# A change to a kernel

A Trainium2 kernel in raw Bass. Each change is traced through the code before it is run; then its result is given, and at the end why.

## The inputs

From the reference program:

~~~python
D_MODEL = 1024
BATCH = 1
SEQ = 256
DEPTH = 2
GRID_W = 64
CTX_LEN = 256
D_INNER = 2 * D_MODEL
SSD_WIDTH = D_INNER // 2
SSD_HEAD_DIM = 64
SSD_HEADS = SSD_WIDTH // SSD_HEAD_DIM
SSD_GROUPS = 2
SSD_STATE = 128
SSD_TAPS = 5
SSD_CHUNK = 128
CONF_WIDTH = D_INNER // 4
CONF_TAPS = 31
SC_WIDTH = D_INNER // 4
SC_TAPS = 3
D_FF = 2816
N_MOD = 9
MACARON_WEIGHT = 0.5
EPS = 1e-6
GN = SSD_GROUPS * SSD_STATE
XBC_WIDTH = SSD_WIDTH + 2 * GN
SSD_IN = XBC_WIDTH + 2 * SSD_HEADS
IN_WIDTH = SSD_IN + SSD_WIDTH + 2 * CONF_WIDTH + 3 * SC_WIDTH
kernel_name = "hybrid_ssd_conformer_shortconv_dit_block"
_drawn_inputs = setup_inputs
def setup_inputs(seed: int = 0) -> dict:
    key = jax.random.key(seed)
    ks = iter(jax.random.split(key, 32))
    nrm = lambda shape, s: jax.random.normal(next(ks), shape, jnp.float32) * s
    L = DEPTH
    dt0 = jnp.exp(jax.random.uniform(next(ks), (L, 2, SSD_HEADS), jnp.float32, np.log(1e-3), np.log(1e-1)))
    return {
        'x': nrm((BATCH, SEQ, D_MODEL), 1.0),
        'c': nrm((BATCH, D_MODEL), 1.0),
        'ctx': nrm((BATCH, CTX_LEN, D_MODEL), 1.0),
        'c_ctx': nrm((D_MODEL,), 1.0),
        'w_mod': nrm((L, D_MODEL, N_MOD * D_MODEL), D_MODEL ** -0.5),
        'b_mod': nrm((L, N_MOD * D_MODEL), 0.02),
        'norm_pre': 1.0 + nrm((L, 3, D_MODEL), 0.05),
        'norm_post': 1.0 + nrm((L, 3, D_MODEL), 0.05),
        'ffn_w_gate': nrm((L, 2, D_MODEL, D_FF), D_MODEL ** -0.5),
        'ffn_w_up': nrm((L, 2, D_MODEL, D_FF), D_MODEL ** -0.5),
        'ffn_w_down': nrm((L, 2, D_FF, D_MODEL), D_FF ** -0.5),
        'w_in': nrm((L, D_MODEL, IN_WIDTH), D_MODEL ** -0.5),
        'ssd_conv_w': nrm((L, SSD_TAPS, XBC_WIDTH), SSD_TAPS ** -0.5),
        'ssd_conv_b': nrm((L, XBC_WIDTH), 0.02),
        'ssd_dt_bias': dt0 + jnp.log(-jnp.expm1(-dt0)),
        'ssd_a_log': jnp.log(jax.random.uniform(next(ks), (L, 2, SSD_HEADS), jnp.float32, 1.0, 16.0)),
        'ssd_d': 1.0 + nrm((L, SSD_HEADS), 0.1),
        'ssd_norm': 1.0 + nrm((L, SSD_WIDTH), 0.05),
        'conf_conv_w': nrm((L, CONF_TAPS, CONF_WIDTH), CONF_TAPS ** -0.5),
        'conf_conv_b': nrm((L, CONF_WIDTH), 0.02),
        'conf_ln_g': 1.0 + nrm((L, CONF_WIDTH), 0.05),
        'conf_ln_b': nrm((L, CONF_WIDTH), 0.02),
        'sc_conv_w': nrm((L, SC_TAPS, SC_WIDTH), SC_TAPS ** -0.5),
        'sc_conv_b': nrm((L, SC_WIDTH), 0.02),
        'w_out': nrm((L, D_INNER, D_MODEL), D_INNER ** -0.5),
    }
def setup_inputs(seed=0):
    import zlib
    import numpy as np
    out = dict(_drawn_inputs(seed))
    spreads = {}
    factors = {'ssd_conv_b': 7.398,
     'ssd_d': 6.263,
     'ssd_norm': 3.129,
     'conf_conv_b': 8.0,
     'conf_ln_g': 5.852,
     'conf_ln_b': 35.163,
     'sc_conv_b': 7.854,
     'ctx': 4.19}
    for name, (base, spread) in spreads.items():
        noise = np.random.default_rng([zlib.crc32(name.encode()), seed]).standard_normal(out[name].shape)
        drawn = base * np.exp(spread * noise) if base else spread * noise
        out[name] = jnp.asarray(drawn.astype(out[name].dtype))
    for name, factor in factors.items():
        out[name] = (out[name] * factor).astype(out[name].dtype)
    return out
~~~

## The kernel

This version passes the check below. Parts that the changes do not touch are left out, as marked.

~~~python
from contextlib import ExitStack
import concourse.bass as bass
from concourse import mybir
F32 = mybir.dt.float32
F32R = mybir.dt.float32r
ALU = mybir.AluOpType
ACT = mybir.ActivationFunctionType
P = 128
CTX = 256
TOK = 512
TT = TOK // P
GRID = 64
EPS = 1e-6
FULL = (0, TOK)
LATENT = (CTX, TOK - CTX)
class Signal:
    def __init__(self, sem):
        self.sem, self.base, self.count = sem, 0, 0
    def inc(self, n=1):
        self.count += n
        return self.sem
    def at(self, k):
        return k + self.base if not isinstance(k, int) or k > 0 else self.base
    def landed(self, k):
        return 16 * k + self.base
    def own(self, but=0):
        return self.count - but
# ... lines 28 to 34 left out
def r32(ap):
    return ap.bitcast(F32)
def panel_src(w, k0, kn, c0):
    return w[k0 * P:(k0 + kn) * P, bass.ds(c0, 2 * P)].rearrange("(k p) n -> p k n", p=P)
# ... lines 39 to 43 left out
    ins = K.nc.scalar.activation(K.wh[:, half, 0:kn, :], K.raw[:, slot, 0:kn, half * P:half * P + P],
                                 ACT.Copy)
# ... lines 46 to 48 left out
    ins = K.nc.vector.tensor_tensor(K.wl[:, half, 0:kn, :], K.raw[:, slot, 0:kn, half * P:half * P + P],
                                    r32(K.wh[:, half, 0:kn, :]), ALU.subtract)
    ins.then_inc(K.lo_done.inc(), 1)
def weight_hi_parts(K, act, panel_k, slot, half, nth):
    act.wait_ge(K.raw_full[slot].sem, K.raw_full[slot].landed(panel_k))
    act.wait_ge(K.half_done.sem, K.half_done.at(nth - 1))
    for done, k in ((K.hi_first, slice(0, 4)), (K.hi_done, slice(4, 8))):
        ins = K.nc.scalar.activation(K.wh[:, half, k, :], K.raw[:, slot, k, half * P:half * P + P], ACT.Copy)
        ins.then_inc(done.inc(), 1)
def weight_lo_pool(K, pool, slot, half, kn, nth):
    for high, count, done, k in ((K.hi_first, nth - 1, K.lo_first, slice(0, 4)), (K.hi_done, nth + 1, K.lo_pool, slice(4, 8))):
        pool.wait_ge(high.sem, high.at(count))
        ins = K.nc.gpsimd.tensor_tensor(K.wl[:, half, k, :], K.raw[:, slot, k, half * P:half * P + P],
                                        r32(K.wh[:, half, k, :]), ALU.subtract)
        ins.then_inc(done.inc(), 1)
def split_ahead_act(K, act, halves=(0, 1)):
    act.wait_ge(K.raw_full[0].sem, K.raw_full[0].own())
    act.wait_ge(K.half_done.sem, K.half_done.own())
    for half in halves:
        ins = K.nc.scalar.activation(K.wh[:, half, :, :], K.raw[:, 0, :, half * P:half * P + P], ACT.Copy)
        ins.then_inc(K.hi_done.inc(), 1)
def split_ahead_dve(K, dve, halves=(0, 1)):
    for half in halves:
        dve.wait_ge(K.hi_done.sem, K.hi_done.own(1 - half))
        ins = K.nc.vector.tensor_tensor(K.wl[:, half, :, :], K.raw[:, 0, :, half * P:half * P + P],
                                        r32(K.wh[:, half, :, :]), ALU.subtract)
        ins.then_inc(K.lo_done.inc(), 1)
def product_half(K, pe, bank, half, kn, xh, xl, tok, first, last, nth, ready=None, after_k=None, low=None,
                 done="half"):
# ... lines 78 to 87 left out
        ins = K.nc.tensor.matmul(bank[:, 0:tn], K.wl[:, half, k, :], h, start=False, stop=last and k == kn - 1)
# ... lines 89 to 92 left out
def product_first_pair(K, pe, banks, uh, ul, tok):
# ... lines 94 to 97 left out
    for step in range(8 + behind):
        for half, k in ((0, step), (1, step - behind)):
# ... lines 100 to 103 left out
            K.nc.tensor.matmul(bank[:, 0:tn], K.wh[:, half, k, :], h, start=k == 0, stop=False)
            K.nc.tensor.matmul(bank[:, 0:tn], K.wh[:, half, k, :], l, start=False, stop=False)
# ... lines 106 to 114 stand in the diff
    if panel == first and group:
        pe.wait_ge(K.mod_row.sem, K.mod_row.at(group))
    n = panel - first
    row, region = 2 * (n % GROUP_ROWS), n // GROUP_ROWS
    for k in range(8):
        tile = COL * (k % 4)
        cond = K.cond[:, COL - 2 + COL * k - row:2 * COL - 2 + COL * k - row]
        out = K.bank[4][tile:tile + COL, region * 2 * P:(region + 1) * 2 * P]
        ins = K.nc.tensor.matmul(out, cond, raw[:, k, :], start=n == 0 and k < 4, stop=True, skip_group_check=True)
    ins.then_inc(K.mod_mm.inc(), 1)
def mod_rows_dve(K, dve, panel, panels, group):
    dve.wait_ge(K.mod_mm.sem, K.mod_mm.at(panel + 1))
# ... lines 127 to 139 stand in the diff
        turned = K.bank[bank][:, region * 2 * COL:(region + 1) * 2 * COL].rearrange("p (t j s) -> p t j s", t=2, s=2)[:, :, 0:n, :]
        f = q + 2 * region * GROUP_ROWS
        out = K.mod[:, layer, f:f + 2 * n, :].rearrange("p (j t) s -> p t j s", t=2)
        bias = K.par[:, layer, 0, f:f + 2 * n].rearrange("p (j t) -> p t j", t=2)
        for t in range(2):
            ins = K.nc.vector.tensor_tensor(out[:, t], turned[:, t], bias[:, t].unsqueeze(2).to_broadcast([P, n, 2]), ALU.add)
    ins.then_inc(K.mod_evac.inc(), 1)
# ... lines 147 to 149 left out
        ins = K.nc.tensor.matmul(K.bank[5 - s][:, t:t + 1], src[:, a + t * P:a + t * P + P], K.ones[:, 0:1],
                                 start=first and t == 0, stop=last, skip_group_check=True)
    ins.then_inc(K.stat_done[s].inc(), 1)
def pair_sums_dve(K, dve, squares, tok, i, nth):
    a, b = squares[:, 2 * i, 0:tok[1]], squares[:, 2 * i + 1, 0:tok[1]]
    dve.wait_ge(K.square_ready[0].sem, K.square_ready[0].at(8 * nth + 2 * i + 2))
    K.nc.vector.tensor_tensor(a, a, b, ALU.add).then_inc(K.pair_ready[0].inc(), 1)
# ... lines 157 to 163 left out
    ins = K.nc.scalar.activation(K.ms[:, 2 * s:2 * s + n], K.bank[5 - s][:, 0:n], ACT.Sqrt, scale=1.0 / width, bias=K.eps[:, 0:1])
# ... lines 165 to 171 left out
def rstd_pe(K, pe, tn, nth, s, bank_tokens=TOK):
    pe.wait_ge(K.rstd_ready[s].sem, K.rstd_ready[s].at(nth))
    for t in range(tn // P):
        bank, at = K.bank[6 + s + t * P // bank_tokens], t * P % bank_tokens
        ins = K.nc.tensor.matmul(bank[:, at:at + P], K.rstd[:, 2 * s + t:2 * s + t + 1].to_broadcast([P, P]), K.ident[:, :],
                                 start=True, stop=True)
# ... lines 178 to 180 left out
def prenorm_act(K, act, layer, which, tok, un_buf, uh):
    t0 = tok[0]
    for j in range(8):
        un = un_buf[:, j % 2, :]
        act.wait_ge(K.un_ready.sem, K.un_ready.at(j + 1))
        for s, a in streams(tok):
            ins = K.nc.scalar.activation(uh[:, j, t0 + a:t0 + a + CTX], un[:, a:a + CTX], ACT.Identity,
                                         bias=K.mod[:, layer, 24 * which + j, s:s + 1])
        ins.then_inc(K.uh_ready.inc(), 1)
def pre_gain_dve(K, dve, layer, which):
    nc = K.nc
    scale = K.mod[:, layer, 8 * (3 * which + 1):8 * (3 * which + 2), :]
    dve.wait_ge(K.mod_evac.sem, K.mod_evac.own())
    nc.vector.tensor_scalar(K.gain[:, :, :], scale, 1.0, None, ALU.add).then_inc(K.dve_step.inc(), 1)
    dve.wait_ge(K.dve_step.sem, K.dve_step.own())
    g = K.par[:, layer, 0, 72 + 8 * which:80 + 8 * which].unsqueeze(2).to_broadcast([P, 8, 2])
    nc.vector.tensor_tensor(K.gain[:, :, :], K.gain[:, :, :], g, ALU.mult).then_inc(K.dve_step.inc(), 1)
def prenorm_dve(K, dve, layer, which, tok, un_buf, uh, ul):
    t0 = tok[0]
    nc = K.nc
    def normed(j):
        dve.wait_ge(K.ul_ready.sem, K.ul_ready.own())
# ... lines 203 to 216 left out
def post_gain_dve(K, dve, layer, which, weight):
# ... lines 218 to 221 left out
    dve.wait_ge(K.dve_step.sem, K.dve_step.own())
    g = K.par[:, layer, 0, 96 + 8 * which:104 + 8 * which].unsqueeze(2).to_broadcast([P, 8, 2])
    nc.vector.tensor_tensor(K.pgain[:, :, :], K.pgain[:, :, :], g, ALU.mult).then_inc(K.pgain_ready.inc(), 1)
def post_tile_act(K, act, bank, j, tok, y, part=None, added=0):
# ... lines 226 to 232 left out
        ins = K.nc.scalar.activation(y[:, j, a:a + CTX], bank[:, a - a0:a - a0 + CTX], ACT.Copy, scale=K.pgain[:, j, s:s + 1])
    ins.then_inc(K.y_ready.inc(), 1)
def post_tile_dve(K, dve, at, ready, added):
# ... lines 236 to 239 left out
    total, more = K.sq[:, 0, a:a + n], K.sq[:, 1, a:a + n]
    K.nc.vector.tensor_tensor(total, total, more, ALU.add).then_inc(K.sq_added.inc(), 1)
POOL_TILES = (0, 1, 3, 4, 6)
OWN_TILES = (2, 5, 7)
SQUARE_ORDER = (0, 2, 1, 3, 5, 4, 6, 7)
def residual_tile_dve(K, dve, i, s, a, j, tok, y):
    t0 = tok[0] + a
    own = y[:, j, a:a + CTX]
    if j in POOL_TILES:
        K.nc.vector.tensor_tensor(own, own, K.bank[6 + s][:, 0:CTX], ALU.mult).then_inc(K.yr_ready.inc(), 1)
        return
    n = OWN_TILES.index(j)
    part = K.bank[2 - 2 * i + n // 2][:, n % 2 * CTX:n % 2 * CTX + CTX]
    K.nc.vector.tensor_tensor(part, own, K.bank[6 + s][:, 0:CTX], ALU.mult).then_inc(K.yb_ready.inc(), 1)
    dve.wait_ge(K.yb_ready.sem, K.yb_ready.at(3 * i + n + 1))
    ins = K.nc.vector.tensor_tensor(K.res[:, j, t0:t0 + CTX], K.res[:, j, t0:t0 + CTX], part, ALU.add)
# ... lines 256 to 269 left out
    ins = K.nc.scalar.activation(y[:, j, a:a + CTX], K.res[:, j, t0:t0 + CTX], ACT.Square)
    ins.then_inc(K.square_ready[s].inc(), 1)
def warm_pe(K, n, bank=4):
    for _ in range(n):
        K.nc.tensor.matmul(K.bank[bank][:, 0:2 * P], K.ident[:, :], K.tri[:, :, :].rearrange("p d n -> p (d n)"), start=True, stop=True)
class OutProduct:
    def __init__(self, K, w, parts, order, xh, xl, tok, xtok, y, halves, panels, before, next_norm, gain, mods=0,
                 mod_h=0, mod_layer=0, mod_q=0):
        self.K, self.w, self.parts, self.xh, self.xl, self.tok, self.xtok, self.y = K, w, parts, xh, xl, tok, xtok, y
        self.order = order
        self.halves, self.panels = halves, panels
        self.streams = streams(tok)
        self.sums = [before.get(s, (0, 0, 0))[0] for s in range(2)]
        self.norms = [before.get(s, (0, 0, 0))[1] for s in range(2)]
        self.squares = [before.get(s, (0, 0, 0))[2] for s in range(2)]
# ... lines 285 to 290 stand in the diff
        self.last = [p == max(q for q in range(len(order)) if order[q][0] == order[p][0]) for p in range(len(order))]
    def src(self, p):
        pair, part = self.order[p]
        return panel_src(self.w, self.kstart[part], self.parts[part], 2 * P * pair), self.parts[part]
# ... lines 295 to 302 stand in the diff
                src, kn = following[p + 2 - self.n_panels]
# ... lines 304 to 306 left out
            load_panel(K, sp, p % 2, src, kn)
    def pe(self, pe, bank_free, before, ready):
        K, n = self.K, 0
        ends = self.streams[-1]
        def part(half, i, nth, first, last, after_k=None):
# ... lines 312 to 314 left out
            k0, kn = self.kstart[part_no], self.parts[part_no]
# ... lines 316 to 318 left out
        for p, (pair, part_no) in enumerate(self.order):
            k0 = self.kstart[part_no]
            for half in range(2):
                j = 2 * pair + half
                if pair < 3:
# ... lines 324 to 328 left out
                    product_half(K, pe, K.bank[2 * (pair % 2) + half], half, self.parts[part_no], lambda k: self.xh(k0 + k),
                                 lambda k: self.xl(k0 + k), self.xtok, self.first[p], self.last[p], self.halves + n,
                                 ready.get(n))
# ... lines 332 to 346 stand in the diff
            part(half, 0, nth + half, False, True)
        if len(self.streams) == 2:
            def sums_after(k):
                if k == 4:
                    self.sums_pe(pe, 0)
# ... lines 352 to 356 left out
            if self.mods:
                pe.wait_ge(K.mod_evac.sem, K.mod_evac.own())
# ... lines 359 to 375 left out
        K, (s, a) = self.K, self.streams[i]
# ... lines 377 to 382 left out
        K, (s, a) = self.K, self.streams[i]
# ... lines 384 to 386 left out
    def act(self, act, skip=0):
        K = self.K
        for n in range(2 * self.n_panels + 2):
# ... lines 390 to 396 stand in the diff
                act.wait_ge(K.half_done.sem, K.half_done.at(self.halves + n - 1))
                post_tile_act(K, act, K.bank[2 * (j // 2 % 2) + j % 2], j, self.tok, self.y, None, j - 1 if j >= 2 else 0)
        def tile(i, half):
            last_stream = i == len(self.streams) - 1
            done, count = (K.half_done, self.halves + 2 * self.n_panels - 1 + half) if last_stream else (K.part_done, 1 + half)
            act.wait_ge(done.sem, done.at(count))
# ... lines 403 to 432 left out
    def dve(self, dve, skip=0):
        K = self.K
        for n in range(2 * self.n_panels + 2):
            p, half = n // 2, n % 2
            if skip <= n < 2 * self.n_panels:
                weight_lo(K, dve, p % 2, half, self.parts[self.order[p][1]], self.halves + n)
# ... lines 439 to 456 stand in the diff
            s = self.streams[i][0]
            rstd_dve(K, dve, CTX, self.norms[s] + norm, s)
        def residual(i, begin, end):
            s, a = self.streams[i]
            if begin == 0:
# ... lines 462 to 465 left out
        def pair(i, n):
            s, a = self.streams[i]
            dve.wait_ge(K.square_ready[s].sem, K.square_ready[s].at(self.squares[s] + 2 * n + 2))
            total, more = (self.y[:, j, a:a + CTX] for j in SQUARE_ORDER[2 * n:2 * n + 2])
            K.nc.vector.tensor_tensor(total, total, more, ALU.add).then_inc(K.pair_ready[s].inc(), 1)
# ... lines 471 to 502 left out
def feed_forward(K, layer, which, tok, mod_layer, mod_q, mods_loop, mods_down, following, next_norm):
# ... lines 504 to 506 left out
    w_mod = K.w_mod[mod_layer] if mod_layer is not None else None
    t0, tn = tok
    FT = K.d_ff // P
    pairs = FT // 2
# ... lines 511 to 517 stand in the diff
            hf = under.enter_context(nc.sbuf_tensor("hf" + tag, [P, FT, tn], F32))
        hl = mem.enter_context(nc.sbuf_tensor("hl" + tag, [P, FT, tn], F32R))
        with ExitStack() as up_mem:
# ... lines 521 to 527 stand in the diff
                         lambda dve: post_gain_dve(K, dve, layer, which, 0.5), mods_down, 4 * pairs if mods_loop else 0, mod_layer,
                         mod_q + (4 * pairs if mods_loop else 0))
        store = None if next_norm else Store(K, mem)
        block = mem.enter_context(nc.Block(no_gpsimd_drain=True))
        @block.sync
        def _(sp):
# ... lines 534 to 549 stand in the diff
            out.sp(sp, following)
            if store:
                store.sp(sp)
        @block.tensor
        def _(pe):
            def trip(i, first):
                for half in range(4):
                    if half % 2 == 0:
                        pe.wait_ge((K.silu_done, K.prod_done)[half // 2].sem, (K.silu_done, K.prod_done)[half // 2].at(2 * i))
# ... lines 559 to 570 stand in the diff
                if late and i == 4:
                    late.pe(pe)
            def bank_free(pair):
                read = (K.silu_done, K.prod_done)[pair]
                pe.wait_ge(read.sem, read.at(FT))
            def hidden_there(n):
                if n in (0, 4):
                    pe.wait_ge(K.hl_done.sem, K.hl_done.at(16 if n == 0 else FT))
            out.pe(pe, bank_free, hidden_there, {})
            if store:
# ... lines 581 to 586 stand in the diff
            prenorm_act(K, act, layer, which, tok, sil, uh)
            def hidden_hi(f):
                act.wait_ge(K.prod_done.sem, K.prod_done.at(f + 1))
                ins = nc.scalar.activation(hh[:, f, :], hf[:, f, :], ACT.Copy)
                ins.then_inc(K.hh_done.inc(), 1)
# ... lines 592 to 621 left out
        def _(dve):
            prenorm_dve(K, dve, layer, which, tok, sil, uh, ul)
            def product(i, j):
                dve.wait_ge(K.silu_done.sem, K.silu_done.at(2 * i + j + 1))
# ... lines 626 to 648 stand in the diff
                trip(i, False, False)
                if late and i == 5:
# ... lines 651 to 657 stand in the diff
class ScanPlan:
    def __init__(self, last):
        self.seqs = (0, 1)
        self.with_y = {0: not last, 1: True}
        self.states = {0: [(0, 0), (1, 0), (1, 1), (0, 1)], 1: [(0, 0), (1, 1)]}
        self.lo_on_dve = tuple(range(SCAN_AT + 1, SCAN_AT + 9))
# ... lines 664 to 668 left out
    def low_parts(self, K, n):
        if n < 2 or n in self.lo_on_dve:
            return self.low_there(K, n), None
        count = n + 1 - len([i for i in range(n + 1) if i < 2 or i in self.lo_on_dve])
        return (K.lo_first.sem, K.lo_first.at(count)), (K.lo_pool.sem, K.lo_pool.at(count))
    def unit(self, n):
# ... lines 675 to 678 left out
        steps, at = [], 0
# ... lines 680 to 686 left out
    def prev(seq, c, d):
        first = c == 0 if d == 0 else c == 1
# ... lines 689 to 705 left out
NH = len(HALVES)
# ... lines 707 to 726 left out
def mix_in(K, M, layer, last, following):
    nc = K.nc
    plan = ScanPlan(last)
    part = LATENT if last else FULL
    p0, pn = part
    steps_per_half = 2 if last else 4
    with ExitStack() as mem:
        def sb(name, shape, dt=F32):
            return mem.enter_context(nc.sbuf_tensor(f"{name}_{layer}", shape, dt))
# ... lines 736 to 741 left out
        with ExitStack() as early:
            def sb_early(name, shape, dt=F32):
                return early.enter_context(nc.sbuf_tensor(f"{name}_{layer}", shape, dt))
# ... lines 745 to 767 left out
        cum_rows = nc.dram_tensor(f"cum_rows_{layer}", [P, P], F32).ap()
# ... lines 769 to 771 left out
        par = K.par[:, layer]
# ... lines 773 to 1310 left out
HEADS, HD, GH = 16, 64, 8
MIX_ORDER = [(0, 1), (1, 1), (0, 0), (1, 0), (2, 0), (2, 1), (3, 0), (3, 1)]
def mix_out(K, M, layer, last, following):
# ... lines 1314 to 1316 left out
    with ExitStack() as mem:
        def sb(name, shape, dt=F32):
            return mem.enter_context(nc.sbuf_tensor(f"{name}_{layer}", shape, dt))
# ... lines 1320 to 1359 left out
        def _(dve):
            def normed(j):
                z = M.xbc[:, j, t0:t0 + tn]
                nc.vector.tensor_tensor(z, z, K.bank[6][:, 0:tn], ALU.mult).then_inc(K.yn_ready.inc(), 1)
# ... lines 1364 to 1386 left out
def mixer(K, layer, last, following):
    nc = K.nc
    M = Kern()
    with ExitStack() as mem:
        def sb(name, shape, dt=F32):
            return mem.enter_context(nc.sbuf_tensor(f"{name}_{layer}", shape, dt))
# ... lines 1393 to 1398 left out
PACKS = 3
def param_rows(K, layer):
    I = K.inputs
    rows = lambda ap: ap.rearrange("(a p) -> a p", p=P)
    return [
# ... lines 1404 to 1410 left out
        (2, 76, rows(I["conf_ln_g"][layer])),
        (2, 80, rows(I["conf_ln_b"][layer])),
        (2, 84, I["sc_conv_w"][layer].rearrange("k (a p) -> (k a) p", p=P)),
        (2, 96, rows(I["sc_conv_b"][layer])),
        (2, 100, rows(I["ssd_norm"][layer])),
# ... lines 1416 to 1424 stand in the diff
        for pack, row, src in param_rows(K, 1):
            sp.dma_start(self.pr[row:row + src.shape[0], pack, :], src).then_inc(K.params_late.inc(16), 16)
        for layer in range(K.layers):
            row = I["ssd_d"][layer].rearrange("(o h) -> o h", o=1).to_broadcast([P, 16])
            sp.dma_start(K.dload[:, layer, :], row).then_inc(K.small_in.inc(16), 16)
            for src, dst in ((I["ssd_dt_bias"], K.dtb), (I["ssd_a_log"], K.alog)):
                row = src[layer].rearrange("(o d) h -> o (d h)", o=1).to_broadcast([P, 32])
                sp.dma_start(dst[:, layer, :], row).then_inc(K.small_in.inc(16), 16)
    def pe(self, pe):
        K = self.K
        pe.wait_ge(K.params_late.sem, K.params_late.at(16 * len(param_rows(K, 1))))
        for n, rows in enumerate(PACK_ROWS):
            ins = K.nc.tensor.transpose(K.bank[5 + n][:, 0:rows], self.pr[0:rows, n, :], K.ident[0:rows, 0:rows])
        ins.then_inc(K.turn.inc(), 1)
    def act(self, act):
        K = self.K
        act.wait_ge(K.turn.sem, K.turn.at(1))
        for n, rows in enumerate(PACK_ROWS):
            ins = K.nc.scalar.activation(K.par[:, 1, n, 0:rows], K.bank[5 + n][:, 0:rows], ACT.Copy)
        ins.then_inc(K.turned.inc(), 1)
    def dve(self, dve):
        K = self.K
        dve.wait_ge(K.small_in.sem, K.small_in.at(16 * 3 * K.layers))
        for half in range(2):
            h = slice(64 * half, 64 * half + 64)
            d = K.dload[h, :, :].rearrange("p l (j two) -> p l two j", two=2)[:, :, half, :]
            K.nc.vector.tensor_copy(K.dskip[h, :, :], d).then_inc(K.small_seen.inc(), 1)
def opening(K, following):
    nc, I = K.nc, K.inputs
    L = K.layers
    with ExitStack() as mem:
        xt = mem.enter_context(nc.sbuf_tensor("xt", [P, TT, 8 * P], F32))
        pr = mem.enter_context(nc.sbuf_tensor("pr", [P, PACKS, P], F32))
        cr = mem.enter_context(nc.sbuf_tensor("cr", [16, P], F32))
        stage = mem.enter_context(nc.sbuf_tensor("stage", [P, 8, 8, 2 * P], F32))
        K.rows = mem.enter_context(nc.sbuf_tensor("mod_rows", [P, 4 * P], F32))
        block = mem.enter_context(nc.Block(no_gpsimd_drain=True))
# ... lines 1462 to 1464 left out
        def _(sp):
            sp.dma_start(cr[0:8, :], I["c_ctx"].rearrange("(a p) -> a p", p=P)).then_inc(K.cond_in.inc(16), 16)
            sp.dma_start(cr[8:16, :], I["c"][0].rearrange("(a p) -> a p", p=P)).then_inc(K.cond_in.inc(16), 16)
            for n in range(8):
                if n == 6:
                    load_panel(K, sp, 0, *following[0])
                src = panel_src(K.w_mod[0], 0, 8, 2 * P * n)
                sp.dma_start(stage[:, n, :, :], src).then_inc(K.stage_full[n].inc(16), 16)
            load_panel(K, sp, 1, *following[1])
        @block.gpsimd
        def _(pool):
            def select(out, pattern, base, mult, op, fill, after):
                pool.wait_ge(K.const_step.sem, after)
                return nc.gpsimd.affine_select(out=out, in_=out, compare_op=op, fill=fill, base=base,
                                               pattern=pattern, channel_multiplier=mult)
            nc.gpsimd.memset(K.ones[:, :], 1.0).then_inc(K.const_step.inc(), 1)
            nc.gpsimd.memset(K.ident[:, :], 0.0).then_inc(K.const_step.inc(), 1)
            nc.gpsimd.memset(K.tri[:, 0, :], 1.0).then_inc(K.const_step.inc(), 1)
            nc.gpsimd.memset(K.tri[:, 1, :], 1.0).then_inc(K.const_step.inc(), 1)
# ... lines 1484 to 1489 stand in the diff
            select(K.fold[:, :], [[-1, COL]], 0, 1, ALU.not_equal, 1.0, n).then_inc(K.fold_step.inc(), 1)
            for tile in range(1, 4):
                pool.wait_ge(K.fold_step.sem, K.fold_step.at(tile))
                nc.gpsimd.affine_select(out=K.fold[:, :], in_=K.fold[:, :], compare_op=ALU.not_equal, fill=1.0, base=-COL * tile,
                                        pattern=[[-1, COL]], channel_multiplier=1).then_inc(K.fold_step.inc(), 1)
            for d, (step, mult) in enumerate((([[1, P]], -1), (line, 1))):
                select(K.tri[:, d, :], step, 0, mult, ALU.is_ge, 0.0, n).then_inc(K.const_step.inc(), 1)
        @block.tensor
        def _(pe):
            def params():
# ... lines 1500 to 1502 left out
                for n in range(PACKS):
                    rows = PACK_ROWS[n]
                    ins = nc.tensor.transpose(K.bank[n][:, 0:rows], pr[0:rows, n, :], K.ident[0:rows, 0:rows])
                    ins.then_inc(K.turn.inc(), 1)
            def mods(first, end):
# ... lines 1508 to 1514 stand in the diff
            mods(0, 2)
# ... lines 1516 to 1537 left out
        def _(act):
            def params():
                for n in range(PACKS):
                    rows = PACK_ROWS[n]
                    act.wait_ge(K.turn.sem, K.turn.at(10 + n))
                    ins = nc.scalar.activation(K.par[:, 0, n, 0:rows], K.bank[n][:, 0:rows], ACT.Copy)
                    ins.then_inc(K.turned.inc(), 1)
            for t in range(TT):
                act.dma_start(xt[:, t, :], x_tiles[t]).then_inc(K.x_in.inc(16), 16)
# ... lines 1547 to 1553 stand in the diff
                act.wait_ge(K.turn.sem, K.turn.at(2 + j))
                nc.scalar.activation(K.res[:, j, :], K.bank[j % 4][:, :], ACT.Copy).then_inc(K.res_tail.inc(), 1)
# ... lines 1556 to 1565 left out
        def _(dve):
# ... lines 1567 to 1578 left out
            dve.wait_ge(K.turned.sem, K.turned.at(PACKS))
# ... lines 1580 to 1582 left out
class Store:
    BANKS = (0, 1, 5, 6)
    def __init__(self, K, mem):
        self.K = K
        self.ot = mem.enter_context(K.nc.sbuf_tensor("ot", [P, 2, 8 * P], F32))
    def pe(self, pe):
        K = self.K
# ... lines 1590 to 1596 left out
    def act(self, act):
        K = self.K
        for n in range(4):
# ... lines 1600 to 1602 left out
            ins.then_inc(K.turned.inc(), 1)
    def sp(self, sp):
        K = self.K
        for n in range(4):
            half = slice(n // 2 * 4 * P, (n // 2 + 1) * 4 * P)
# ... lines 1608 to 1614 stand in the diff
    K.layers = inputs["w_mod"].shape[0]
    K.d_ff = inputs["ffn_w_gate"].shape[3]
    K.w_mod, K.w_gate, K.w_up, K.w_down = (inputs[n] for n in ("w_mod", "ffn_w_gate", "ffn_w_up", "ffn_w_down"))
    K.w_in, K.w_out = inputs["w_in"], inputs["w_out"]
    assert inputs["w_mod"].shape[1] == 8 * P and K.d_ff % (2 * P) == 0 and 16 * P < K.d_ff <= 24 * P
    L = K.layers
    with ExitStack() as ctx:
        def sb(name, shape, dt=F32):
            return ctx.enter_context(nc.sbuf_tensor(name, shape, dt))
        K.signals = []
        def signal(name):
            K.signals.append(Signal(ctx.enter_context(nc.semaphore(name))))
            return K.signals[-1]
        K.a_exp = signal("a_exp")
        K.act_read = signal("act_read")
        K.act_step = signal("act_step")
        K.b_ready = signal("b_ready")
        K.b_turned = signal("b_turned")
        K.cb_mm = signal("cb_mm")
        K.cb_ready = signal("cb_ready")
        K.cent_ready = signal("cent_ready")
        K.cond_in = signal("cond_in")
        K.cond_ready = signal("cond_ready")
        K.const_step = signal("const_step")
        K.conv_done = signal("conv_done")
        K.cum_read = signal("cum_read")
        K.cum_ready = signal("cum_ready")
        K.decay_ready = signal("decay_ready")
        K.cumt_mm = signal("cumt_mm")
        K.cumt_out = signal("cumt_out")
        K.cumt_saved = signal("cumt_saved")
        K.decay_in = [signal(f"decay_in{n}") for n in range(DECAYS)]
        K.dt_abs = signal("dt_abs")
        K.dt_exp = signal("dt_exp")
        K.dt_ln = signal("dt_ln")
        K.dt_out = signal("dt_out")
        K.dt_mm = signal("dt_mm")
        K.dt_rows = signal("dt_rows")
        K.dt_raw = signal("dt_raw")
        K.dt_ready = signal("dt_ready")
        K.dt_u = signal("dt_u")
        K.dtw_hi = signal("dtw_hi")
        K.dtw_in = signal("dtw_in")
        K.dtw_ready = signal("dtw_ready")
        K.dve_read = signal("dve_read")
        K.dve_step = signal("dve_step")
        K.e_ready = signal("e_ready")
        K.g_ready = signal("g_ready")
        K.half_done = signal("half_done")
        K.hh_done = signal("hh_done")
        K.hi_done = signal("hi_done")
        K.hi_first = signal("hi_first")
        K.lo_first = signal("lo_first")
        K.hl_done = signal("hl_done")
        K.ln_ready = signal("ln_ready")
        K.lo_pool = signal("lo_pool")
        K.lo_done = signal("lo_done")
        K.m_ready = signal("m_ready")
        K.mean_ready = signal("mean_ready")
        K.mod_evac = signal("mod_evac")
        K.fold_step = signal("fold_step")
# ... lines 1676 to 1681 stand in the diff
        K.pads_zero = signal("pads_zero")
        K.part_done = signal("part_done")
        K.params_in = signal("params_in")
        K.params_late = signal("params_late")
        K.pgain_ready = signal("pgain_ready")
        K.prod_done = signal("prod_done")
        K.rb_ready = [signal(f"rb_ready{s}") for s in range(2)]
        K.res_ready = signal("res_ready")
        K.res_tail = signal("res_tail")
        K.yr_ready = signal("yr_ready")
        K.yb_ready = signal("yb_ready")
        K.square_ready = [signal(f"square_ready{s}") for s in range(2)]
# ... lines 1694 to 1719 left out
        K.xh_ready = signal("xh_ready")
# ... lines 1721 to 1733 stand in the diff
        K.tri = sb("tri", [P, 2, P])
# ... lines 1735 to 1737 left out
        sb("filler", [P, FILLER])
# ... lines 1739 to 1770 left out
~~~

## The check

Each version is built for the chip and then run in the instruction-level simulator with its race detector on. The run must end, and the outputs must be finite and agree with the reference within bounds. A version can fail by a data race, a semaphore race, a deadlock, NaN or inf, wrong values, a read of memory that it has not written, or a refusal by the build. The simulator fills memory that was never written with NaN and refuses most reads of bytes that still belong to an earlier tile. The race detector takes semaphore waits and drains, with what follows from them, as order. Queue order serves between TensorE's matmuls and transposes, except in the row-tile case below; on another engine it does not order a compute instruction's write after an earlier compute instruction's read, whatever the distance. It also counts as data races, when nothing orders them, two engines on one PSUM bank and 32-partition quadrant, reads included; two matmuls from different row tiles of one tiling mode into one bank and quadrant; and two Pool instructions in which different Q7 cores both read or both write the same 16 partitions, the cores being counted from each operand's start partition. A wait on an engine's compute instruction covers its earlier compute instructions. Most reads of SBUF or PSUM bytes last written under another tensor's name are refused, padding included.

## Change 1, to the kernel above

~~~diff
--- before.py
+++ after.py
@@ -106,9 +106,62 @@
             ins = K.nc.tensor.matmul(bank[:, 0:tn], K.wl[:, half, k, :], h, start=False, stop=k == 7)
             if k == 7:
                 ins.then_inc(K.half_done.inc(), 1)
-def load_mod(K, sp, w_mod, q, panel):
-    sp.wait_ge(K.mod_mm.sem, K.mod_mm.at(panel - 1))
-    sp.dma_start(K.raw_mod[:, panel % 2], panel_src(w_mod, 0, 8, P * q)).then_inc(K.mod_full[panel % 2].inc(16), 16)
+MOD_TILES = 4
+CHUNK_K = 2
+CHUNKS_PER_SET = 8 // CHUNK_K
+CHUNK_STEPS = 2 * CHUNK_K
+MOD_SLOTS = 3
+def load_mod(K, sp, w_mod, q, chunk):
+    k0, c0 = chunk % CHUNKS_PER_SET * CHUNK_K, P * (q + chunk // CHUNKS_PER_SET * MOD_TILES)
+    src = w_mod[k0 * P:(k0 + CHUNK_K) * P, bass.ds(c0, MOD_TILES * P)].rearrange("(k p) n -> p k n", p=P)
+    sp.wait_ge(K.mod_step.sem, K.mod_step.at(CHUNK_STEPS * (chunk - MOD_SLOTS + 1)))
+    sp.dma_start(K.raw_mod[:, chunk % MOD_SLOTS], src).then_inc(K.mod_full[chunk % MOD_SLOTS].inc(16), 16)
+def mod_weigh_dve(K, dve, chunk, first, sums):
+    n, part = (chunk - first) // CHUNKS_PER_SET, chunk % CHUNKS_PER_SET
+    full = K.mod_full[chunk % MOD_SLOTS]
+    dve.wait_ge(full.sem, full.landed(chunk // MOD_SLOTS + 1))
+    if part == 0:
+        dve.wait_ge(K.mod_mm.sem, K.mod_mm.at(sums + n // 2))
+    for kk in range(CHUNK_K):
+        k = part * CHUNK_K + kk
+        for s in range(2):
+            total, w = K.mod_acc[:, n % 2, s, :], K.raw_mod[:, chunk % MOD_SLOTS, kk, :]
+            c = K.cond[:, COL - 2 + COL * k + s:COL - 1 + COL * k + s]
+            if k == 0:
+                ins = K.nc.vector.tensor_scalar(total, w, c, None, ALU.mult)
+            else:
+                dve.wait_ge(K.mod_step.sem, K.mod_step.own(1))
+                ins = K.nc.vector.scalar_tensor_tensor(total, w, c, total, ALU.mult, ALU.add)
+            ins.then_inc(K.mod_step.inc(), 1)
+def mod_sum_pe(K, pe, n, count, first, group):
+    if group and n == 0:
+        pe.wait_ge(K.mod_row.sem, K.mod_row.at(group))
+    sets = min(2, count - n)
+    pe.wait_ge(K.mod_step.sem, K.mod_step.at(CHUNK_STEPS * (first + CHUNKS_PER_SET * (n + sets))))
+    for i in range(sets):
+        for s in range(2):
+            tile, row = COL * (2 * i + s), 2 * (n + i) + s
+            ins = K.nc.tensor.matmul(K.bank[4][tile:tile + COL, :], K.unit[:, COL - 1 - row:2 * COL - 1 - row], K.mod_acc[:, i, s, :],
+                                     start=n == 0, stop=True, skip_group_check=True)
+    ins.then_inc(K.mod_mm.inc(), 1)
+def mod_set_rows_dve(K, dve, sums, group):
+    dve.wait_ge(K.mod_mm.sem, K.mod_mm.at(sums))
+    dve.wait_ge(K.mod_fold.sem, K.mod_fold.at(group))
+    K.nc.vector.tensor_copy(K.rows[:, :], K.bank[4][:, :]).then_inc(K.mod_row.inc(), 1)
+def mod_set_turn_pe(K, pe, group):
+    pe.wait_ge(K.mod_row.sem, K.mod_row.at(group + 1))
+    pe.wait_ge(K.mod_evac.sem, K.mod_evac.at(group))
+    for t in range(MOD_TILES):
+        ins = K.nc.tensor.matmul(K.bank[7][:, t * COL:t * COL + COL], K.rows[:, t * P:t * P + P], K.fold[:, :], start=True, stop=True)
+    ins.then_inc(K.mod_fold.inc(), 1)
+def mod_set_out_dve(K, dve, layer, q, sets, group):
+    dve.wait_ge(K.mod_fold.sem, K.mod_fold.at(group + 1))
+    turned = K.bank[7][:, 0:MOD_TILES * COL].rearrange("p (t j s) -> p t j s", t=MOD_TILES, s=2)[:, :, 0:sets, :]
+    out = K.mod[:, layer, q:q + MOD_TILES * sets, :].rearrange("p (j t) s -> p t j s", t=MOD_TILES)
+    bias = K.par[:, layer, 0, q:q + MOD_TILES * sets].rearrange("p (j t) -> p t j", t=MOD_TILES)
+    for t in range(MOD_TILES):
+        ins = K.nc.vector.tensor_tensor(out[:, t], turned[:, t], bias[:, t].unsqueeze(2).to_broadcast([P, sets, 2]), ALU.add)
+    ins.then_inc(K.mod_evac.inc(), 1)
 COL = 32
 GROUP_ROWS = COL // 2
 def mod_mm(K, pe, raw, panel, group, first):
@@ -127,13 +180,13 @@
     dve.wait_ge(K.mod_fold.sem, K.mod_fold.at(group))
     cols = 2 * P * -(-panels // GROUP_ROWS)
     K.nc.vector.tensor_copy(K.rows[:, 0:cols], K.bank[4][:, 0:cols]).then_inc(K.mod_row.inc(), 1)
-def mod_turn_pe(K, pe, panels, group, bank=7):
+def mod_turn_pe(K, pe, panels, group, bank):
     pe.wait_ge(K.mod_row.sem, K.mod_row.at(group + 1))
     pe.wait_ge(K.mod_evac.sem, K.mod_evac.at(group))
     for t in range(2 * -(-panels // GROUP_ROWS)):
         ins = K.nc.tensor.matmul(K.bank[bank][:, t * COL:t * COL + COL], K.rows[:, t * P:t * P + P], K.fold[:, :], start=True, stop=True)
     ins.then_inc(K.mod_fold.inc(), 1)
-def mod_out_dve(K, dve, layer, q, panels, group, bank=7):
+def mod_out_dve(K, dve, layer, q, panels, group, bank):
     dve.wait_ge(K.mod_fold.sem, K.mod_fold.at(group + 1))
     for region in range(-(-panels // GROUP_ROWS)):
         n = min(panels - region * GROUP_ROWS, GROUP_ROWS)
@@ -285,6 +338,8 @@
         self.mods, self.mod_h, self.mod_layer, self.mod_q = mods, mod_h, mod_layer, mod_q
         self.next_norm, self.norm_follows, self.gain = next_norm, bool(next_norm), gain
         self.mod_group = 1 if mod_h else 0
+        self.mod_sets, self.loop_sets = mods // MOD_TILES, mod_h // MOD_TILES
+        self.loop_sums = (self.loop_sets + 1) // 2
         self.kstart = [sum(parts[:n]) for n in range(len(parts))]
         self.n_panels = len(order)
         self.first = [p == min(q for q in range(len(order)) if order[q][0] == order[p][0]) for p in range(len(order))]
@@ -295,8 +350,9 @@
     def sp(self, sp, following):
         K = self.K
         for p in range(self.n_panels):
-            if p < self.mods // 2:
-                load_mod(K, sp, K.w_mod[self.mod_layer], self.mod_q + 2 * p, self.mod_h // 2 + p)
+            for c in (2 * p + 1, 2 * p + 2):
+                if (2 if self.mod_h else MOD_SLOTS) <= c < self.mods:
+                    load_mod(K, sp, K.w_mod[self.mod_layer], self.mod_q - self.mod_h, self.mod_h + c)
             if p + 2 < self.n_panels:
                 src, kn = self.src(p + 2)
             elif p + 2 - self.n_panels < len(following):
@@ -332,15 +388,14 @@
                 elif not self.last[p]:
                     for i in range(len(self.streams)):
                         part(half, i, self.halves + n, self.first[p], False)
-                h = self.mod_h + n
-                if half and n < self.mods:
-                    full = K.mod_full[h // 2 % 2]
-                    pe.wait_ge(full.sem, full.landed(h // 4 + 1))
-                    mod_mm(K, pe, K.raw_mod[:, h // 2 % 2], h // 2, self.mod_group, self.mod_h // 2)
-                if n == 0 and self.mod_group:
-                    mod_turn_pe(K, pe, self.mod_h // 2, 0)
+                if n == 0 and self.loop_sets % 2:
+                    mod_sum_pe(K, pe, self.loop_sets - 1, self.loop_sets, 0, 0)
+                if n == 1 and self.mod_group:
+                    mod_set_turn_pe(K, pe, 0)
+                if n < self.mods and (n % 8 == 7 or n == self.mods - 1):
+                    mod_sum_pe(K, pe, n // 8 * 2, self.mod_sets, self.mod_h, self.mod_group)
                 if self.mods and n == self.mods + 1:
-                    mod_turn_pe(K, pe, self.mods // 2, self.mod_group)
+                    mod_set_turn_pe(K, pe, self.mod_group)
                 n += 1
         nth = self.halves + n - 2
         for half in range(2):
@@ -390,7 +445,7 @@
             p, half = n // 2, n % 2
             if skip <= n < 2 * self.n_panels:
                 weight_hi(K, act, self.panels + p // 2, p % 2, half, self.parts[self.order[p][1]], self.halves + n)
-            if n == 2:
+            if n == 6:
                 act.wait_ge(K.pgain_ready.sem, K.pgain_ready.at(1))
             if n >= 2 and self.last[p - 1] and self.order[p - 1][0] < 3:
                 j = 2 * self.order[p - 1][0] + half
@@ -439,18 +494,20 @@
             if n >= 2 and self.last[p - 1] and 0 < self.order[p - 1][0] * 2 + half < 6:
                 j = 2 * self.order[p - 1][0] + half
                 post_tile_dve(K, dve, (0, self.tok[1]), j + 1, j - 1)
-            if n == 0 and self.mod_group:
-                mod_rows_dve(K, dve, self.mod_h // 2 - 1, self.mod_h // 2, 0)
-            if n == 1:
+            if n == 1 and self.mod_group:
+                mod_set_rows_dve(K, dve, self.loop_sums, 0)
+            if n < self.mods:
+                mod_weigh_dve(K, dve, self.mod_h + n, self.mod_h, self.loop_sums)
+            if n == 2:
                 if self.mod_group:
-                    mod_out_dve(K, dve, self.mod_layer, self.mod_q - self.mod_h, self.mod_h // 2, 0)
+                    mod_set_out_dve(K, dve, self.mod_layer, self.mod_q - self.mod_h, self.loop_sets, 0)
                 self.gain(dve)
-            if n == 2 and self.next_norm:
+            if n == 3 and self.next_norm:
                 pre_gain_dve(K, dve, *self.next_norm)
             if self.mods and n == self.mods + 1:
-                mod_rows_dve(K, dve, (self.mod_h + self.mods) // 2 - 1, self.mods // 2, self.mod_group)
+                mod_set_rows_dve(K, dve, self.loop_sums + (self.mod_sets + 1) // 2, self.mod_group)
         if self.mods:
-            mod_out_dve(K, dve, self.mod_layer, self.mod_q, self.mods // 2, self.mod_group)
+            mod_set_out_dve(K, dve, self.mod_layer, self.mod_q, self.mod_sets, self.mod_group)
         def tile_squares(i, half):
             post_tile_dve(K, dve, (self.streams[i][1], CTX), 7 + 2 * i + half, 5 + (half and 1 + 2 * i))
         def factors(i, norm):
@@ -511,7 +568,8 @@
     with ExitStack() as mem:
         tag = f"{layer}{which}"
         if mods_loop or mods_down:
-            K.raw_mod = mem.enter_context(nc.sbuf_tensor("raw_mod" + tag, [P, 2, 8, 2 * P], F32))
+            K.raw_mod = mem.enter_context(nc.sbuf_tensor("raw_mod" + tag, [P, MOD_SLOTS, CHUNK_K, MOD_TILES * P], F32))
+            K.mod_acc = mem.enter_context(nc.sbuf_tensor("mod_acc" + tag, [P, 2, 2, MOD_TILES * P], F32))
             K.rows = mem.enter_context(nc.sbuf_tensor("mod_rows" + tag, [P, 4 * P], F32))
         hh = mem.enter_context(nc.sbuf_tensor("hh" + tag, [P, FT, tn], F32R))
         with ExitStack() as under:
@@ -521,7 +579,7 @@
             uh = up_mem.enter_context(nc.sbuf_tensor("uh" + tag, [P, 8, TOK], F32R))
             ul = up_mem.enter_context(nc.sbuf_tensor("ul" + tag, [P, 8, TOK], F32R))
             sil = up_mem.enter_context(nc.sbuf_tensor("sil" + tag, [P, 2, TOK], F32))
-            late = LateParams(K, up_mem) if (layer, which) == (0, 0) else None
+            late = LateParams(K) if (layer, which) == (0, 0) else None
         y = mem.enter_context(nc.sbuf_tensor("y" + tag, [P, 8, TOK], F32))
         out = OutProduct(K, w_down, (8, 8, FT - 16), [(pair, part) for pair in range(4) for part in ((0, 1, 2) if pair < 3 else (2, 0, 1))], lambda k: hh[:, k, :], lambda k: hl[:, k, :], tok, (0, tn), y,
                          4 * pairs, pairs, {}, next_norm,
@@ -534,16 +592,18 @@
             def next_panels(i, gate, up):
                 sp.wait_ge(K.lo_done.sem, K.lo_done.at(4 * i + 2))
                 load_panel(K, sp, 0, *gate)
-                if mods_loop:
-                    load_mod(K, sp, w_mod, mod_q + 4 * i + 2, 2 * i + 1)
+                mod_chunks(max(4 * i + 2, MOD_SLOTS), 4 * i + 4)
                 sp.wait_ge(K.lo_done.sem, K.lo_done.at(4 * i + 4))
                 load_panel(K, sp, 1, *up)
-            if mods_loop:
-                load_mod(K, sp, w_mod, mod_q, 0)
+                mod_chunks(4 * i + 4, 4 * i + 6)
+            def mod_chunks(begin, end):
+                for c in range(begin, min(end, CHUNKS_PER_SET * pairs + mods_down)):
+                    if mods_loop:
+                        load_mod(K, sp, w_mod, mod_q, c)
+            for c in range(MOD_SLOTS if mods_loop or mods_down else 0):
+                load_mod(K, sp, w_mod, mod_q, c)
             for i in range(pairs - 1):
                 next_panels(i, (panel_src(w_gate, 0, 8, 2 * P * i + 2 * P), 8), (panel_src(w_up, 0, 8, 2 * P * i + 2 * P), 8))
-                if mods_loop:
-                    load_mod(K, sp, w_mod, mod_q + 4 * i + 4, 2 * i + 2)
                 if late and i == 1:
                     late.sp(sp)
             next_panels(pairs - 1, out.src(0), out.src(1))
@@ -559,12 +619,12 @@
                     if first and half == 0:
                         product_first_pair(K, pe, K.bank, uh, ul, tok)
                     elif not (first and half == 1):
+                        def sums_after(k):
+                            if k == 1:
+                                mod_sum_pe(K, pe, i - 2, pairs, 0, 0)
                         product_half(K, pe, K.bank[half], half % 2, 8, lambda k: uh[:, k, :], lambda k: ul[:, k, :], tok,
-                                     True, True, 4 * i + half)
-                    if mods_loop and half % 2:
-                        panel = 2 * i + half // 2
-                        pe.wait_ge(K.mod_full[panel % 2].sem, K.mod_full[panel % 2].landed(panel // 2 + 1))
-                        mod_mm(K, pe, K.raw_mod[:, panel % 2], panel, 0, 0)
+                                     True, True, 4 * i + half, None,
+                                     sums_after if mods_loop and half == 0 and i >= 2 and i % 2 == 0 else None)
             trip(0, True)
             for i in range(1, pairs):
                 trip(i, False)
@@ -581,6 +641,10 @@
                 store.pe(pe)
         @block.gpsimd
         def _(pool):
+            for f in range(FT):
+                pool.wait_ge(K.hh_done.sem, K.hh_done.at(f + 1))
+                ins = nc.gpsimd.tensor_tensor(hl[:, f, :], hf[:, f, :], r32(hh[:, f, :]), ALU.subtract)
+                ins.then_inc(K.hl_done.inc(), 1)
             residual_pool(K, pool, tok, y)
         @block.scalar
         def _(act):
@@ -626,23 +690,23 @@
                 dve.wait_ge(K.half_done.sem, K.half_done.at(4 * i + 2 + j + 1))
                 ins = nc.vector.tensor_tensor(hf[:, 2 * i + j, :], sil[:, j, 0:tn], K.bank[2 + j][:, 0:tn], ALU.mult)
                 ins.then_inc(K.prod_done.inc(), 1)
-            def hidden_lo(f):
-                dve.wait_ge(K.hh_done.sem, K.hh_done.at(f + 1))
-                ins = nc.vector.tensor_tensor(hl[:, f, :], hf[:, f, :], r32(hh[:, f, :]), ALU.subtract)
-                ins.then_inc(K.hl_done.inc(), 1)
             def trip(i, first, last):
+                def weigh(part):
+                    if mods_loop:
+                        mod_weigh_dve(K, dve, CHUNKS_PER_SET * i + part, 0, 0)
                 if not first:
                     weight_lo(K, dve, 0, 1, 8, 4 * i + 1)
-                if not first:
-                    hidden_lo(2 * i - 1)
+                weigh(0)
                 weight_lo(K, dve, 1, 0, 8, 4 * i + 2)
+                weigh(1)
                 weight_lo(K, dve, 1, 1, 8, 4 * i + 3)
+                weigh(2)
                 if not last:
                     weight_lo(K, dve, 0, 0, 8, 4 * i + 4)
                 else:
                     weight_lo(K, dve, 0, 0, out.parts[0], 4 * pairs)
                 product(i, 0)
-                hidden_lo(2 * i)
+                weigh(3)
                 product(i, 1)
             trip(0, True, False)
             for i in range(1, pairs - 1):
@@ -651,7 +715,6 @@
                     late.dve(dve)
             trip(pairs - 1, False, True)
             weight_lo(K, dve, 0, 1, out.parts[0], 4 * pairs + 1)
-            hidden_lo(FT - 1)
             out.dve(dve, skip=2)
     K.end_phase(bool(following))
 CHUNKS = 2
@@ -1416,9 +1479,9 @@
     ]
 PACK_ROWS = (120, 124, 108)
 class LateParams:
-    def __init__(self, K, mem):
+    def __init__(self, K):
         self.K = K
-        self.pr = mem.enter_context(K.nc.sbuf_tensor("pr_late", [P, PACKS, P], F32))
+        self.pr = K.rows[:, 0:PACKS * P].rearrange("p (n r) -> p n r", n=PACKS)
     def sp(self, sp):
         K, I = self.K, self.K.inputs
         assert K.layers == 2
@@ -1484,6 +1547,9 @@
             nc.gpsimd.memset(K.cond[:, :], 0.0).then_inc(K.const_step.inc(), 1)
             nc.gpsimd.memset(K.fold[:, :], 0.0).then_inc(K.const_step.inc(), 1)
             nc.gpsimd.memset(K.eps[:, :], EPS).then_inc(K.const_step.inc(), 1)
+            nc.gpsimd.memset(K.unit[:, 0:COL - 1], 0.0).then_inc(K.const_step.inc(), 1)
+            nc.gpsimd.memset(K.unit[:, COL - 1:COL], 1.0).then_inc(K.const_step.inc(), 1)
+            nc.gpsimd.memset(K.unit[:, COL:], 0.0).then_inc(K.const_step.inc(), 1)
             n = K.const_step.count
             line = [[-1, P]]
             select(K.ident[:, :], line, 0, 1, ALU.not_equal, 1.0, n).then_inc(K.const_step.inc(), 1)
@@ -1508,7 +1574,7 @@
                 for panel in range(first, end):
                     pe.wait_ge(K.stage_full[panel].sem, K.stage_full[panel].landed(1))
                     mod_mm(K, pe, stage[:, panel], panel, 0, 0)
-            pe.wait_ge(K.const_step.sem, K.const_step.at(10))
+            pe.wait_ge(K.const_step.sem, K.const_step.at(13))
             pe.wait_ge(K.cond_in.sem, K.cond_in.at(32))
             nc.tensor.transpose(K.bank[0][:, 0:16], cr[:, :], K.ident[0:16, 0:16]).then_inc(K.turn.inc(), 1)
             pe.wait_ge(K.cond_ready.sem, K.cond_ready.at(1))
@@ -1547,7 +1613,7 @@
             for pack, row, src in param_rows(K, 0):
                 act.dma_start(pr[row:row + src.shape[0], pack, :], src).then_inc(K.params_in.inc(16), 16)
             act.wait_ge(K.turn.sem, K.turn.at(1))
-            act.wait_ge(K.const_step.sem, K.const_step.at(10))
+            act.wait_ge(K.const_step.sem, K.const_step.at(13))
             cond = K.cond[:, COL - 2:COL - 2 + 8 * COL].rearrange("p (k c) -> p k c", c=COL)[:, :, 0:2]
             nc.scalar.activation(cond, K.bank[0][:, 0:16].rearrange("p (s k) -> p k s", k=8), ACT.Silu).then_inc(K.cond_ready.inc(), 1)
             for j in range(1, 8, 2):
@@ -1608,7 +1674,7 @@
             sp.wait_ge(K.turned.sem, K.turned.at(n + 1))
             sp.dma_start(K.out[0, n % 2 * P:(n % 2 + 1) * P, half], self.ot[:, n % 2, half]).then_inc(K.stored.inc(16), 16)
         sp.wait_ge(K.stored.sem, K.stored.at(64))
-FILLER = 142
+FILLER = 142 - 64
 def hybrid_block(nc, inputs, out):
     K = Kern()
     K.nc, K.inputs, K.out = nc, inputs, out
@@ -1676,6 +1742,7 @@
         K.mod_fold = signal("mod_fold")
         K.mod_mm = signal("mod_mm")
         K.mod_row = signal("mod_row")
+        K.mod_step = signal("mod_step")
         K.ms_ready = [signal(f"ms_ready{s}") for s in range(2)]
         K.off_mm = signal("off_mm")
         K.off_used = signal("off_used")
@@ -1721,13 +1788,14 @@
         K.xl_ready = signal("xl_ready")
         K.yn_ready = signal("yn_ready")
         K.raw_full = [signal(f"raw_full{n}") for n in range(2)]
-        K.mod_full = [signal(f"mod_full{n}") for n in range(2)]
+        K.mod_full = [signal(f"mod_full{n}") for n in range(MOD_SLOTS)]
         K.stage_full = [signal(f"stage_full{n}") for n in range(8)]
         K.bank = [ctx.enter_context(nc.psum_tensor(f"bank{n}", [P, 512], F32)) for n in range(8)]
         K.par = sb("par", [P, L, PACKS, P])
         K.mod = sb("mod", [P, L, 72, 2])
         K.cond = sb("cond", [P, COL - 2 + 8 * COL])
         K.fold = sb("fold", [P, COL])
+        K.unit = sb("unit", [P, 2 * COL])
         K.gain, K.pgain = sb("gain", [P, 8, 2]), sb("pgain", [P, 8, 2])
         K.ms, K.rstd, K.eps = sb("ms", [P, TT]), sb("rstd", [P, TT]), sb("eps", [P, 16])
         K.ident, K.ones = sb("ident", [P, P]), sb("ones", [P, P])
~~~

### Trace

1. The diff, hunk by hunk.
 - `load_mod` now moves chunks (2 k-tiles by 512 columns) through three `raw_mod` slots. New helpers weigh on VectorE into `mod_acc`, sum on TensorE into bank 4, copy to `rows`, turn in bank 7 and add to `K.mod`.
 - `mod_turn_pe` and `mod_out_dve` lose their default bank.
 - `OutProduct` gets set counts, new loads, sums, turns, and shifted gain steps (n 1→2, 2→3; ACT's pgain wait 2→6).
 - `feed_forward` gets new buffers, `LateParams` placed in `rows`, chunk loads, sums inside trips, and `hidden_lo` moved to Pool.
 - Opening gets three `unit` memsets and const_step waits 10→13.
 - `FILLER` falls by 64; `mod_step`, a third `mod_full` and `unit` are added.

2. Chunk loads in the loop. FT=22, so pairs=11 and there are 44 loop chunks. Chunks 0..2 are issued first. Trip i=0 issues 3 and then 4,5; i=1 issues 6,7 and 8,9; i=10 issues 42,43 and then 44,45, capped by `mods_down`. `out.sp` begins at c=2, global chunk 46, because `(2 if self.mod_h else MOD_SLOTS) <= c`. There is no gap and no repeat. With no loop, chunks 0..2 are preloaded and the rest start at c=3.

3. Is a slot overwritten early? Chunk c waits for `mod_step.at(4*(c-2))`. Each chunk gives 2×2 increments, so this is the end of chunk c-3, the previous user of the slot. The data side waits `full.landed(chunk // 3 + 1)`; one DMA per slot semaphore is in flight at a time, so the count of 16 is unambiguous.

4. Accumulation. At k=1, s=0, two increments exist and `own(1)` asks for one: the (k=0, s=0) write. In general the same total was written two increments before, which is what `own(1)` covers. The Trainium skill says VectorE's drain does not make a same-engine read-after-write safe, so this wait is needed, and it is present. The in-place operand overlaps exactly. The `cond` column `COL - 2 + COL*k + s` matches the opening's layout; the last one is 255 of 286.

5. Reuse of `mod_acc`. Set n uses half n%2 and waits `mod_mm.at(sums + n // 2)`. Set 2 needs one sum, which consumed sets 0 and 1; set 10 needs five. TensorE sums at trips i=2,4,6,8,10, which is five. Set 10 is summed at out n=0, the sixth, and `loop_sums` = 6. Out set 0 waits for six, so half 0 is not overwritten while set 10 is read.

6. Do the waits close a cycle? At trip i, k==1, TensorE waits for `mod_step` 16i, the end of trip i-1's `weigh(3)`. That follows `product(i-1, 0)`, which needs silu_done 2(i-1)+1 and, from TensorE, half_done 4(i-1)+3, issued earlier. Chunk 4i+3 waits for weigh(0) of trip i. Chunk 4i+5 waits for weigh(2), which stands before the `weight_lo` of the next panel 0, and that panel was requested earlier. In the down phase chunk c waits for VectorE at n=c-3, while panels are loaded two ahead. VectorE at n=0 waits for the sixth sum, after product 0; its low weights were split before `out.dve(dve, skip=2)`. At n=1 rows waits for that same sum, TensorE's turn follows product 1, and VectorE takes it out at n=2. Nothing waits backwards.

7. Sum matmuls. `unit` has its one at column 31; the window 31-row..62-row puts it at position row. The highest loop row is 21, below 32. The slices stay within 64. Output is 32 partitions by 512 fp32, one bank. The first pair starts all four column tiles; by the skill's PSUM page `first_mm` clears only the quadrants written, so the four starts do not disturb each other. Set 10 touches tiles 0 and 32 only and accumulates. All use 128 contraction rows, so no two row tiles meet. `fold` then adds the four tiles, giving column 2j+s, which `(t j s)` reads. The second group waits `mod_row.at(group)` before restarting bank 4.

8. Down sums with 12 chunks as an example: n=7 sums sets 0,1; n=11 sums set 2; the count is 2, equal to (3+1)//2. A `mods_down` that is not a multiple of 4 would lose columns. The call sites are left out. Layer 0 needs 72-16-44=12, which fits.

9. Hidden low parts on Pool. The read of `hf[f]` waits for `hh_done`, which ACT gives after waiting for `prod_done`, so the product's write is ordered too. By the indentation, `hl` is allocated after `under` closes, so `hl[f]` may lie on `hf[f]`. The operation is then an exact in-place subtraction, and ACT's read of `hf[f]` is finished by that wait. TensorE waits `hl_done` 16 at n=0 and FT at n=4, and the only printed increments are Pool's. All operands are SBUF and start on the same partition, so each Q7 core stays in its own rows.

10. Could `y` be written while Pool is still working? The first `post_tile_act` is at n=6 and waits for half_done of five products, the fifth being n=4, which itself waited for all of `hl_done`. Ordered even if bytes overlap.

11. The shifted `pgain` wait. ACT first uses `pgain` when pair 0 is finished: p-1=2, hence n=6, both in the feed-forward order and in `MIX_ORDER`. VectorE makes it at n=2, before the low part of n=6. The gain for the next norm reads after `mod_evac.own()`.

12. `LateParams` in `K.rows`: 384 of 512 columns. The DMA writes and the transposes read the same tensor, so the name agrees. VectorE overwrites `rows` only after `mod_mm` 6, a TensorE instruction later than `late.pe` at i=4.

13. Banks. Statistics use banks 5 and 4. In a trip the first bank 4 sum is at i=2, after prenorm. The turn to bank 7 waits for `mod_row` from VectorE, so VectorE's prenorm reads of bank 7 are done.

14. Opening. There were 7 memsets and 3 selects on const_step, making 10; three more make 13, and both printed waits follow. `n` becomes 10 and precedes the selects. The opening's bank arguments are left out.

15. Space, per partition. `raw_mod` 12288 + `mod_acc` 8192 against 16384 is +4096; `pr_late` gives back 1536 in (0,0). `unit` +256 equals the filler's -256. Feed-forward: hh 45056, hf/hl shared 45056, uh and ul 32768, sil 4096, mod buffers 20480, rows 2048, total 149504. Printed persistent names give 8336; weights (32768) and `res` (16384) inferred from use make 57488, and about 4.7 KiB more is plausible for `sq` and small tables. That is near 211800 of about 212800. The remaining declarations are left out, so this stays a risk, not a finding.

16. Weighing. The added producer and consumer pairs traced above have waits with matching counts. The riskiest access is the rewrite of `mod_acc` at k=0, closed by `dve.wait_ge(K.mod_mm.sem, K.mod_mm.at(sums + n // 2))`. What remains is space and the unseen `mods_down` values. The forecast is a pass.

Verdict before the run: it passes the check (chance of passing: 80 in 100).

### Result

The version passed the check. It also gave the right result on a Trainium2 chip.

## Why change 1 passed

A near version deadlocked:

~~~text
DeadlockException: Deadlock detected!
simulate(): machine quiescent with 53 timeline(s) still parked — deadlock:
  core 0 I-2499: parked on SemWait { wait: SyncWait { sync_type: semaphore, id: 139, ant_name: Some("hh_done"), wait_mode: sem_ge_imm, wait_value: Some(3), wait_reg: None }, receive_overhead_ns: 35 }
  core 0 I-2622: parked on SemWait { wait: SyncWait { sync_type: semaphore, id: 164, ant_name: Some("prod_done"), wait_mode: sem_ge_imm, wait_value: Some(3), wait_reg: None }, receive_overhead_ns: 8 }
[cut]
~~~

From that version to this one:

~~~diff
--- before.py
+++ after.py
@@ -352,5 +352,5 @@
         for p in range(self.n_panels):
             for c in (2 * p + 1, 2 * p + 2):
-                if MOD_SLOTS - 1 - self.mod_h < c < self.mods:
+                if (2 if self.mod_h else MOD_SLOTS) <= c < self.mods:
                     load_mod(K, sp, K.w_mod[self.mod_layer], self.mod_q - self.mod_h, self.mod_h + c)
             if p + 2 < self.n_panels:
@@ -593,5 +593,5 @@
                 sp.wait_ge(K.lo_done.sem, K.lo_done.at(4 * i + 2))
                 load_panel(K, sp, 0, *gate)
-                mod_chunks(4 * i + 3, 4 * i + 4)
+                mod_chunks(max(4 * i + 2, MOD_SLOTS), 4 * i + 4)
                 sp.wait_ge(K.lo_done.sem, K.lo_done.at(4 * i + 4))
                 load_panel(K, sp, 1, *up)
~~~

Chunk coverage could most easily have broken: VectorE weighs all 44 loop chunks in order, so SyncE must request each one. `mod_chunks(max(4 * i + 2, MOD_SLOTS), 4 * i + 4)` gives chunk 3 at i=0 and 6, 7 at i=1; `mod_chunks(4 * i + 4, 4 * i + 6)` gives 4, 5 and 8, 9. The `max` acts only at i=0, where it skips chunk 2, which is preloaded.

The near version began at `4 * i + 3`, so i=1 issued 7 alone and chunk 6 was never requested. VectorE's weigh(2) of trip 1 needs the third landing in slot 0. The next load there, chunk 9, waits for `mod_step` 28, which only chunk 6 can complete. VectorE therefore stops before `product(1, 0)`, the third `prod_done`. The message shows waits on `prod_done` 3 and `hh_done` 3: likely ACT's `hidden_hi(2)` and Pool's low part of f=2. The part of the message shown does not print VectorE's own wait; the code supplies it.

The rule is the code's: every semaphore value above 0 waited for needs an issued increment that does not itself depend on the wait. The passing version ran correctly in the simulator and on the chip.

The trace in hindsight. The forecast was right. Step 2 decided it, by listing 3, then 4, 5, then 6, 7 and 8, 9 up to 44, 45, with `out.sp` going on at 46; steps 3 and 6 add the slot wait and show that the waits close no cycle. Recounted: 4·(9-2)=28 for chunk 9, five loop sums and a sixth at out n=0, const_step 7+3+3=13, mod buffers 12288+8192=20480 bytes. Steps 8, 14 and 15 leaned on left-out call sites or declarations, and step 15 partly on inferred sizes. The result settles the space doubt, since the version built, and the `mods_down` doubt for these inputs, since the values agreed.

To carry over. When a load stream is regrouped into smaller chunks and issued from several places, list the chunk numbers each place issues for the first two trips and the last, and check that they join without a gap. A skipped chunk in a slot ring stalls its consumer when the slot's next load waits for that same consumer.
